# A change to a kernel

A Trainium2 kernel in Tile. Each change is traced through the code before it is run; then its result is given, and at the end why.

## The inputs

From the reference program:

~~~python
D_MODEL = 1024
BATCH = 1
SEQ = 1024
DEPTH = 2
N_MIXERS = 2
CONV_WIDTH = 31
POOL_WINDOWS = (2, 4, 8, 16)
N_POOL_GROUPS = len(POOL_WINDOWS)
POOL_GROUP_DIM = D_MODEL // N_POOL_GROUPS
D_FF = ((8 * D_MODEL // 3 + 255) // 256) * 256
N_ADA = 6
EPS = 1e-6
N_CONV_LAYERS = (DEPTH + 1) // 2
N_POOL_LAYERS = DEPTH // 2
kernel_name = "hybrid_conformer_conv_multiscale_pool_trunk"
_drawn_inputs = setup_inputs
def setup_inputs(seed: int = 0) -> dict:
    key = jax.random.key(seed)
    ks = iter(jax.random.split(key, 32))
    D, F = D_MODEL, D_FF
    nrm = lambda shape, s: jax.random.normal(next(ks), shape, jnp.float32) * s
    return {
        "x": nrm((BATCH, SEQ, D), 1.0),
        "c": nrm((BATCH, D), 1.0),
        "ada_w": nrm((DEPTH, D, N_ADA * D), 0.5 * D ** -0.5),
        "ada_b": nrm((DEPTH, N_ADA * D), 0.01),
        "norm_mix_g": 1.0 + nrm((DEPTH, D), 0.02),
        "norm_ffn_g": 1.0 + nrm((DEPTH, D), 0.02),
        "conv_w1": nrm((N_CONV_LAYERS, D, 2 * D), D ** -0.5),
        "conv_b1": nrm((N_CONV_LAYERS, 2 * D), 0.01),
        "conv_wdw": nrm((N_CONV_LAYERS, CONV_WIDTH, D), CONV_WIDTH ** -0.5),
        "conv_bdw": nrm((N_CONV_LAYERS, D), 0.01),
        "conv_ln_g": 1.0 + nrm((N_CONV_LAYERS, D), 0.02),
        "conv_ln_b": nrm((N_CONV_LAYERS, D), 0.01),
        "conv_w2": nrm((N_CONV_LAYERS, D, D), D ** -0.5),
        "conv_b2": nrm((N_CONV_LAYERS, D), 0.01),
        "pool_w": nrm((N_POOL_LAYERS, N_POOL_GROUPS, POOL_GROUP_DIM, POOL_GROUP_DIM), POOL_GROUP_DIM ** -0.5),
        "pool_ls": 1.0 + nrm((N_POOL_LAYERS, D), 0.02),
        "ffn_w_gate": nrm((DEPTH, D, F), D ** -0.5),
        "ffn_w_up": nrm((DEPTH, D, F), D ** -0.5),
        "ffn_w_down": nrm((DEPTH, F, D), F ** -0.5),
        "final_g": 1.0 + nrm((D,), 0.02),
    }
def setup_inputs(seed=0):
    import zlib
    import numpy as np
    out = dict(_drawn_inputs(seed))
    spreads = {}
    factors = {'ada_b': 2.817,
     'norm_mix_g': 3.078,
     'norm_ffn_g': 2.879,
     'conv_b1': 8.0,
     'conv_bdw': 5.308,
     'conv_ln_g': 3.871,
     'conv_ln_b': 8.0,
     'conv_b2': 5.964,
     'pool_ls': 4.758,
     'final_g': 2.836}
    for name, (base, spread) in spreads.items():
        noise = np.random.default_rng([zlib.crc32(name.encode()), seed]).standard_normal(out[name].shape)
        drawn = base * np.exp(spread * noise) if base else spread * noise
        out[name] = __import__('jax').numpy.asarray(drawn.astype(out[name].dtype))
    for name, factor in factors.items():
        out[name] = (out[name] * factor).astype(out[name].dtype)
    return out
~~~

## The kernel

This version passes the check below. Parts that the changes do not touch are left out, as marked.

~~~python
# ... lines 1 to 3 stand in the diff
from concourse import mybir
from concourse.masks import make_identity
from concourse._compat import with_exitstack
F32 = mybir.dt.float32
F32R = mybir.dt.float32r
I32 = mybir.dt.int32
AF = mybir.ActivationFunctionType
ALU = mybir.AluOpType
MUL, ADD, SUB = ALU.mult, ALU.add, ALU.subtract
P = 128
D = 1024
S = 1024
KT = D // P
F = 2816
NF = F // P
DEPTH = 2
CW = 31
HALO = CW - 1
WINDOWS = (2, 4, 8, 16)
# ... lines 23 to 38 stand in the diff
    ("ada_b", DEPTH * 6 * KT), ("norm_mix_g", DEPTH * KT), ("norm_ffn_g", DEPTH * KT),
    ("conv_b1", 2 * KT), ("conv_bdw", KT), ("conv_ln_g", KT), ("conv_ln_b", KT), ("conv_b2", KT),
    ("c", KT), ("pool_ls", KT), ("final_g", KT), ("conv_wdw", CW * KT),
):
    _COLS[_name] = _n
    _n += _w
NVEC = _n
class Chunk:
    def __init__(self, i):
        self.i = i
        self.t0, self.n, nb = CHUNKS[i]
# ... lines 50 to 73 stand in the diff
@with_exitstack
def trunk(ctx, tc, xT, c, vec, ada, adan, w1, w2, wgu, wdn, wpl, out):
    nc = tc.nc
    ctx.enter_context(tc.manual_schedule(engines={mybir.EngineType.PE}))
    clock = {"PE": 0.0, "V": 0.0, "G": 0.0, "S": 0.0}
    V_ = Engine(nc.vector, "V", clock, PRICES["V"], lambda i: order(i))
    G_ = Engine(nc.gpsimd, "G", clock, PRICES["G"], lambda i: order(i))
    S_ = Engine(nc.scalar, "S", clock, PRICES["S"], lambda i: order(i))
# ... lines 82 to 84 left out
    edge = mybir.DependencyInfo(mybir.DependencyClass.NoSync, mybir.DependencyReason.DATA)
    def matmul(out, lhsT, rhs, start, stop):
        n = out.shape[-1]
        clock["PE"] += n / 2400 * (1 if rhs.dtype == F32R else 4) + 0.0025
        last_mm[0] = nc.tensor.matmul(out, lhsT, rhs, start=start, stop=stop).ins.name
    def order(ins):
        if behind[0] and last_mm[0] is not None:
            tc.add_manual_dep(ins.ins, last_mm[0], edge, reason="behind the products")
        return ins
    class Dma:
# ... lines 95 to 100 stand in the diff
        return V_ if v <= g else G_
    cst = ctx.enter_context(tc.tile_pool(name="cst", bufs=1))
    slots = ctx.enter_context(tc.tile_pool(name="slots", bufs=2 * KT))
    wts = ctx.enter_context(tc.tile_pool(name="wts", bufs=W_BUFS))
    raws = ctx.enter_context(tc.tile_pool(name="raws", bufs=4))
    tmp = ctx.enter_context(tc.tile_pool(name="tmp", bufs=2))
    ps = ctx.enter_context(tc.tile_pool(name="ps", bufs=4, space=bass.MemoryType.PSUM))
    uid = [0]
    def nm(s):
        uid[0] += 1
        return f"{s}_{uid[0]}"
    tasks = []
    forced = [False]
# ... lines 114 to 119 left out
    def pace(ahead=AHEAD):
        for t in [t for t in tasks if t.urgent or getattr(t, "free", False)]:
            while step(t, "V"):
                pass
        moved = True
        while moved and tasks:
            moved = False
            for e in "VG":
                if clock[e] < clock["PE"] + ahead:
                    moved = any(step(t, e) for t in list(tasks)) or moved
    def finish(*these):
        forced[0] = True
        for t in these:
            while not t.done:
                e = "V" if clock["V"] <= clock["G"] else "G"
                o = "VG"[e == "V"]
                if not any(step(q, e) for q in [t] + tasks) and not any(step(q, o) for q in [t] + tasks):
                    raise RuntimeError("nothing moves")
                clock["PE"] = max(clock["PE"], min(clock["V"], clock["G"]))
        forced[0] = False
    class Task:
        def __init__(self, gen, urgent=False, at=None):
            self.gen, self.done, self.urgent, self.until, self.mark = gen, False, urgent, 0.0, None
            tasks.insert(0 if urgent else len(tasks) if at is None else at, self)
        def step(self, e):
            if e != "V" or self.done or clock["PE"] < self.until and not forced[0]:
                return False
            try:
                if self.mark is None:
                    self.mark = clock["PE"] - V_.spent
                said = next(self.gen)
                if said == "wait":
                    return False
                if said == "load":
                    self.until = clock["PE"] + LOAD
                elif said is not None:
                    self.until = (self.mark + V_.spent if self.urgent else clock["V"]) + DELAY[said]
                    self.mark = None
            except StopIteration:
                self.done = True
                tasks.remove(self)
            return True
    chunks = A, B = [Chunk(0), Chunk(1)]
    TMPW = max(nb for _, _, nb in CHUNKS)
    def slot(ch, name, dt=F32R):
        return slots.tile([P, ch.n], dt, tag=f"s{ch.i}", name=nm(name))
    def wslot(ch, name, dt=F32):
        return slots.tile([P, ch.width], dt, tag=f"u{ch.i}", name=nm(name), bufs=KT)
    def bank(name):
        return ps.tile([P, 512], F32, tag="mm", name=nm(name))
    def two_banks(name):
        return ps.tile([P, 2, 512], F32, tag="ca", name=nm(name), bufs=2)
    alt = [0]
# ... lines 173 to 179 stand in the diff
    def temp(n, name="t", bufs=4):
        t = tmp.tile([P, TMPW], F32, tag=name, name=nm(name), bufs=bufs)
        return t[:, :n]
    def wide(ap, ch):
        return ap if len(ch.subs) == 1 else ap.rearrange("p (a b) -> p a b", a=len(ch.subs))
    def pwide(b, ch):
        return b[:, 0, : ch.n] if len(ch.subs) == 1 else b[:, : len(ch.subs), : ch.subs[0][1]]
    cact = cst.tile([P, D], F32, name="cact")
# ... lines 188 to 198 stand in the diff
    for t in range(PHALO):
        G_.memset(recip[:, t : t + 1], 1.0 / (t + 1))
    ccols = cst.tile([P, KT, 32], F32, name="ccols")
    halves = cst.tile([P, 2], F32, name="halves")
    G_.memset(ccols, 0.0)
    G_.memset(halves, 0.0)
    for g in range(4):
        G_.memset(halves[32 * g : 32 * g + 1, g // 2 : g // 2 + 1], 1.0)
    def V(name, j, n=1):
        b = _COLS[name] + j
        return vecs[:, b : b + n]
    mod = cst.tile([P, DEPTH * 6 * KT], F32, name="mod")
    scale_m = cst.tile([P, DEPTH * KT], F32, name="scale_m")
    scale_f = cst.tile([P, DEPTH * KT], F32, name="scale_f")
    gate_m = cst.tile([P, DEPTH * KT], F32, name="gate_m")
    gate_f = cst.tile([P, DEPTH * KT], F32, name="gate_f")
    uhalo = cst.tile([P, KT, HALO], F32, name="uhalo")
    phalo = uhalo[:, :, :PHALO]
    st = {}
    def ada_dot(w, l, j, k):
        b = (l * 6 + j) * KT + k
        V_.scalar_tensor_tensor(w, w, 1.0, cact, op0=MUL, op1=MUL, accum_out=mod[:, b : b + 1])
    def ada_task(l, j):
        def gen():
            def load(k):
                w = raws.tile([P, D], F32, tag="raw", name=nm("adaw"))
                sync.dma_start(w, ada[(l * 6 + j) * KT + k])
                return w
# ... lines 227 to 235 left out
    def ada_post(l, j, k, n, eng):
        b = (l * 6 + j) * KT + k
        m = mod[:, b : b + n]
        eng.tensor_tensor(m, m, V("ada_b", b, n), op=ADD)
        ada_gains(l, j, k, n, eng)
    def ada_gains(l, j, k, n, eng):
# ... lines 242 to 244 left out
        if j in (1, 4):
            dst, g = (scale_m, "norm_mix_g") if j == 1 else (scale_f, "norm_ffn_g")
            dst = dst[:, lk : lk + n]
            eng.tensor_scalar(dst, m, 1.0, None, op0=ADD)
            eng.tensor_tensor(dst, dst, V(g, lk, n), op=MUL)
        elif j in (2, 5):
            dst = (gate_m if j == 2 else gate_f)[:, lk : lk + n]
# ... lines 252 to 254 left out
    def ada_columns(j):
        acc = None
        for q in range(KT // 2):
            ws = []
            for k in (2 * q, 2 * q + 1):
                w = raws.tile([P, D], F32, tag="raw", name=nm("adan"))
# ... lines 261 to 263 left out
            acc = bank("ada") if acc is None else acc
# ... lines 265 to 273 left out
        yield "spread"
        cols = bank("adac")
        for i in range(4):
            matmul(cols[:, 2 * i : 2 * i + 2], rows[i // 2][:, i % 2 * P : i % 2 * P + P], halves, start=True, stop=True)
        m = mod[:, j * KT : (j + 1) * KT]
        V_.tensor_tensor(m.rearrange("p (h i) -> p h i", h=2), cols[:, :KT].rearrange("p (i h) -> p h i", h=2),
                         V("ada_b", j * KT, KT).rearrange("p (h i) -> p h i", h=2), op=ADD)
        ada_gains(0, j, 0, KT, G_)
# ... lines 282 to 291 stand in the diff
        return wt
    def products(outs, wt, k, act, subs, first, last):
        wk = slice(k * P, (k + 1) * P)
        for i, (wp, a) in enumerate(((0, 0), (0, 1), (1, 0))):
            for b, (o, n) in zip(outs, subs):
# ... lines 297 to 304 stand in the diff
        for _ in range(3):
            V_.tensor_tensor(t, y, y, op=MUL)
            yield
            V_.scalar_tensor_tensor(t, t, -0.5, v, op0=MUL, op1=MUL)
            yield
            V_.scalar_tensor_tensor(y, t, 1.5, y, op0=ADD, op1=MUL)
# ... lines 311 to 334 stand in the diff
        yield "stats"
        b = bank("var")
        matmul(b[:, :n], ones, acc, start=True, stop=True)
# ... lines 338 to 343 stand in the diff
            if acc is None:
                acc = temp(n, "acc", 2)
                S_.activation(acc, s, AF.Square)
            else:
                sq = temp(n)
                S_.activation(sq, s, AF.Square)
                V_.tensor_tensor(acc, acc, sq, op=ADD)
            yield
        return acc
    def xsub(ch, k, o, n):
        return x[ch.i][k][:, o : o + n]
    def rms(ch, s, keep=False):
        o, n = ch.subs[s]
        acc = yield from sum_sq([xsub(ch, k, o, n) for k in range(KT)], n)
        return (yield from mean_rsqrt(acc, n, ch, keep))
    def now(gen):
        while True:
            try:
                next(gen)
            except StopIteration as e:
                return e.value
    def modulated(ch, l, ffn, h, s, rstd, k):
        o, n = ch.subs[s]
        lk = l * KT + k
        t = temp(n)
        sc = (scale_f if ffn else scale_m)[:, lk : lk + 1]
        sh = shift(l, 3 if ffn else 0, k)
        V_.scalar_tensor_tensor(t, xsub(ch, k, o, n), sc, rstd, op0=MUL, op1=MUL)
# ... lines 372 to 385 stand in the diff
    def run_units(cap):
        queue = [w for ws, _ in units for w in ws]
        loaded = []
        used = [0]
        def ahead(free):
            while queue and len(loaded) + used[0] - free < cap:
                loaded.append(load_weight(queue.pop(0)))
                if len(loaded) > 1:
                    break
        for ws, emit in units:
            def take():
                ahead(0)
                used[0] += 1
                return loaded.pop(0)
# ... lines 400 to 403 left out
    def conv_u(ch, p):
        u = st["u", ch.i, p] = wslot(ch, "u")
        if ch.i == 0:
            G_.memset(u[:, :HALO], 0.0)
        else:
            G_.tensor_copy(u[:, :HALO], uhalo[:, p, :])
        return u
    def conv_glu(ch, p, s, ba, bg):
        u = st["u", ch.i, p]
        o, n = ch.subs[s]
        sg = temp(n)
        S_.activation(sg, bg[:, :n], AF.Sigmoid, bias=V("conv_b1", KT + p))
# ... lines 416 to 435 stand in the diff
            self.next, self.acc, self.part, self.busy = 0, None, None, 0
            tasks.append(self)
        def step(self, e):
            ch, p = self.ch, self.p
            n = ch.n
            u = st["u", ch.i, p]
            w = lambda j: V("conv_wdw", j * KT + p)
            if self.done:
                return False
            if self.next < CW - 1:
# ... lines 446 to 454 left out
                if e == "V":
                    src = wide(u[:, j : j + n], ch)
# ... lines 457 to 474 left out
                return False
            if self.part is not None:
                V_.tensor_tensor(self.acc, wide(self.part, ch), self.acc, op=ADD)
            d = wide(u[:, HALO : HALO + n], ch)
            V_.scalar_tensor_tensor(d, d, w(CW - 1), self.acc, op0=MUL, op1=ADD)
            self.done = True
            tasks.remove(self)
# ... lines 482 to 487 stand in the diff
            acc = temp(n, "acc", 2)
            for k in range(1, KT):
                while not (st["taps", ch.i][k - 1] and st["taps", ch.i][k]):
                    yield "wait"
                V_.tensor_tensor(acc, vs[s][0] if k == 1 else acc, vs[s][k], op=ADD)
                yield
# ... lines 494 to 506 stand in the diff
                sw = temp(n)
                S_.activation(sw, vs[s][k], AF.Silu, bias=V("conv_ln_b", k), scale=V("conv_ln_g", k))
                hi, lo = hv[k][0][:, o : o + n], hv[k][1][:, o : o + n]
                S_.copy(hi, sw)
# ... lines 511 to 528 stand in the diff
            if ch.i == 0:
                G_.memset(hp[k][:, :PHALO], 0.0)
            else:
                G_.tensor_copy(hp[k][:, :PHALO], phalo[:, k, :])
        for s, (o, n) in enumerate(ch.subs):
            rstd = yield from rms(ch, s, True)
            for k in range(KT):
# ... lines 536 to 543 left out
    def pool_mixed(ch, k):
# ... lines 545 to 548 left out
        bufs = [raws.tile([P, D], F32, tag="raw", name=nm("win")) for _ in range(2 if w > 2 else 1)]
        cur, have, i = h, 1, 0
        while have < w:
            first = PHALO - (w - 2 * have)
# ... lines 553 to 563 left out
        hi, lo = st["mx", ch.i, k] = slot(ch, "mxhi"), slot(ch, "mxlo")
# ... lines 565 to 567 left out
    def pool_out(ch, l, pair):
        def emit(take):
            wt = take()
            for gi in range(2):
                g = pair * 2 + gi
                for m in range(2):
                    d = g * 2 + m
                    b, both = outputs("y", len(ch.subs), True)
                    for kk in range(2):
                        products([b[s][:, :n] for s, (_, n) in enumerate(ch.subs)], wt, (gi * 2 + kk) * 2 + m,
                                 st["mx", ch.i, g * 2 + kk], ch.subs, kk == 0, kk == 1)
                    update(ch, d, b, both, gate_m, l)
                pace()
        unit(emit, wpl[pair])
    def update(ch, d, b, both, gate, l):
        gate = gate[:, l * KT + d : l * KT + d + 1]
        if both is not None:
            xs = wide(x[ch.i][d], ch)
            V_.scalar_tensor_tensor(xs, pwide(both, ch), gate, xs, op0=MUL, op1=ADD)
        else:
# ... lines 588 to 606 stand in the diff
                S_.activation(t, outs[0][s], AF.Silu)
                V_.tensor_tensor(t, t, outs[1][s], op=MUL)
# ... lines 609 to 661 stand in the diff
        t = two_banks("first")
        fb += [t[:, 0], t[:, 1]]
    ada_m = ada.rearrange("(l j k) p d -> l k p j d", l=DEPTH, j=6)
# ... lines 665 to 678 stand in the diff
                matmul(fb[q][:, : A.n], wt[:, wp, wq], h_a[k][a], start=k == 0 and i == 0, stop=k == KT - 1 and i == 2)
        if k == KT - 3:
            x_after = last_mm[0]
    for e in clock:
        clock[e] = max(clock.values())
    for k in range(KT):
        d = nc.sync.dma_start(x[1][k], xT[:, k, B.t0 : B.t0 + B.n])
        tc.add_manual_dep(d.ins, x_after, edge, reason="after what the start needs")
# ... lines 687 to 690 left out
    T = {}
    def put(name, gen, urgent=False):
        def emit(take):
            T[name] = Task(gen(), urgent)
        unit(emit)
    def need(*names):
        unit(lambda take: finish(*(T[n] for n in names)))
    def taps(ch, *ps):
        def emit(take):
            for p in ps:
                T["taps", ch.i, p] = Taps(ch, p)
        unit(emit)
    def ada_put(l, *js):
        def emit(take):
            for j in js:
                T["ada", l, j] = ada_task(l, j)
        unit(emit)
    def ada_first(take):
        def gen():
            for j in (2, 3, 4, 5):
                yield from ada_columns(j)
# ... lines 712 to 735 stand in the diff
    fa = ffn(A, 0, False)
# ... lines 737 to 748 stand in the diff
            yield from pool_mixed(ch, k)
    def with_pool(us, ch, at, out_at):
        for i, (e, ws) in enumerate(us):
            if i == at:
                if ch.i == 0:
                    need(("ada", 1, 0), ("ada", 1, 1), ("ada", 1, 2))
                put(("pool", ch.i), lambda: pool(ch))
            if i == out_at:
                need(("pool", ch.i))
                for q in range(2):
                    pool_out(ch, 1, q)
                put(("nf", ch.i), lambda: norm(ch, 1, True, ("hn", ch.i), True))
            unit(e, *ws)
        need(("nf", ch.i))
        unit(lambda take: st.__setitem__(("h", ch.i), st["hn", ch.i]))
    fb_ = ffn(B, 0, True)
# ... lines 765 to 779 stand in the diff
    import concourse.bacc as _bacc
    from concourse.bass_utils import run_bass_kernel_spmd as _run
    A = lambda a: np.ascontiguousarray(np.asarray(a))
    rows = lambda a: np.asarray(a).reshape(-1, P)
    vec = np.concatenate([rows(v) for v in (
        ada_b, norm_mix_g, norm_ffn_g, conv_b1, conv_bdw, conv_ln_g, conv_ln_b, conv_b2, c, pool_ls, final_g, conv_wdw)])
    def tiles(w, f):
# ... lines 787 to 798 left out
        "w2": A(tiles(np.asarray(conv_w2)[0], KT)),
# ... lines 800 to 804 left out
    feed, args = {}, []
    for name, a in arrays.items():
        feed[f"in_{name}_dram"] = a
        args.append(nc.dram_tensor(f"in_{name}_dram", a.shape, mybir.dt.from_np(a.dtype), kind="ExternalInput").ap())
    args.append(nc.dram_tensor("out_0_dram", (P, KT, S), F32, kind="ExternalOutput").ap())
# ... lines 810 to 812 left out
    got = np.asarray(r.results[0]["out_0_dram"])
    return np.ascontiguousarray(got.transpose(2, 1, 0)).reshape(1, S, D)
~~~

## The check

Each version is built for the chip and then run in the instruction-level simulator with its race detector on. The run must end, and the outputs must be finite and agree with the reference within bounds. A version can fail by a data race, a semaphore race, a deadlock, NaN or inf, wrong values, a read of memory that it has not written, or a refusal by the build. The simulator fills memory that was never written with NaN and refuses most reads of bytes that still belong to an earlier tile. Tile gives a tile its slot at its first write; tiles of one tag take their slots in the order in which the code first writes them, while other ready work may be reordered; a deadlock over slots is found when the kernel is built. The race detector takes semaphore waits and drains, with what follows from them, as order. Queue order serves between TensorE's matmuls and transposes, except in the row-tile case below; on another engine it does not order a compute instruction's write after an earlier compute instruction's read, whatever the distance. It also counts as data races, when nothing orders them, two engines on one PSUM bank and 32-partition quadrant, reads included; two matmuls from different row tiles of one tiling mode into one bank and quadrant; and two Pool instructions in which different Q7 cores both read or both write the same 16 partitions, the cores being counted from each operand's start partition. A wait on an engine's compute instruction covers its earlier compute instructions. Most reads of SBUF or PSUM bytes last written under another tensor's name are refused, padding included.

## Change 1, to the kernel above

~~~diff
--- before.py
+++ after.py
@@ -1,3 +1,4 @@
+import math
 from contextlib import ExitStack, contextmanager
 import concourse.bass as bass
 import concourse.tile as tile
@@ -23,16 +24,19 @@
 PHALO = max(WINDOWS) - 1
 EPS = 1e-6
 CHUNKS = ((0, 416, 416), (416, 608, 304))
+CENTRED = (0, 2, 3, 1, 5, 6, 4, 7)
+ENDS = ((0, 352), (352, 256))
 GROUP = 3
 W_BUFS = 6
-HOLD = 2
+HOLD = 1
 FIRST = 3
-HOLD_LN = 2
-OUT_B = 4
+SHARE = 1
+HOLD_LN = 0
+OUT_B = 2
 LOAD = 6.0
-AHEAD = 1.5
+AHEAD = 3
 LATER = 300
-DELAY = {"stats": 2.0, "spread": 1.5}
+DELAY = {"stats": 3, "spread": 1.5}
 _COLS = {}
 _n = 0
 for _name, _w in (
@@ -50,24 +54,24 @@
         self.subs = [(o, nb) for o in range(0, self.n, nb)]
         self.width = HALO + self.n
 PRICES = {
-    "V": {"": (0.065, 0.00106)},
-    "G": {"": (0.065, 0.00225), "tensor_scalar": (0.06, 0.0014), "memset": (0.06, 0.0), "tensor_copy": (0.1, 0.0)},
-    "S": {"": (0.11, 0.00083)},
+    "V": {"": (0.07, 0.00104, 0.06)},
+    "G": {"": (0.15, 0.0021, 0.06), "tensor_scalar": (0.2, 0.0009, 0.06), "memset": (0.06, 0.0, 0.0), "tensor_copy": (0.2, 0.0, 0.0)},
+    "S": {"": (0.1, 0.00083, 0.09)},
 }
 class Engine:
     def __init__(self, eng, key, clock, prices, order):
         self.eng, self.key, self.clock, self.prices, self.order = eng, key, clock, prices, order
         self.spent = 0.0
-    def price(self, name, n):
-        fixed, each = self.prices.get(name, self.prices[""])
-        return fixed + n * each
+    def price(self, name, n, scalars=0):
+        fixed, each, scalar = self.prices.get(name, self.prices[""])
+        return fixed + n * each + scalars * scalar
     def __getattr__(self, name):
         def issue(out, *args, **kw):
-            n = 1
-            for d in out.shape[1:]:
-                n *= d
-            self.clock[self.key] = max(self.clock[self.key], self.clock["PE"]) + self.price(name, n)
-            self.spent += self.price(name, n)
+            n = math.prod(out.shape[1:])
+            scalars = sum(1 for a in (*args, *kw.values()) if n > 1 and hasattr(a, "shape") and a.shape[-1] == 1)
+            cost = self.price(name, n, scalars)
+            self.clock[self.key] = max(self.clock[self.key], self.clock["PE"]) + cost
+            self.spent += cost
             self.last = self.order(getattr(self.eng, name)(out, *args, **kw))
             return self.last
         return issue
@@ -95,6 +99,12 @@
         def dma_start(self, *a):
             return order(nc.sync.dma_start(*a))
     sync = Dma()
+    last_load = [None]
+    def load_next(dst, src):
+        d = nc.sync.dma_start(dst, src)
+        if last_load[0] is not None:
+            tc.add_manual_dep(d.ins, last_load[0], edge, reason="loads in order")
+        last_load[0] = d.ins.name
     def either(n):
         now = clock["PE"]
         v, g = (max(clock[e], now) + engines[e].price("tensor_tensor", n) for e in "VG")
@@ -173,7 +183,7 @@
     def outputs(name, count, spread):
         if spread:
             alt[0] += count
-            if count == 2 and alt[0] % 4 == 0 or count == 1 and alt[0] % 8 in (0, 1, 2, 3) and False:
+            if count == 2 and alt[0] % 4 == 0:
                 b = two_banks(name)
                 return [b[:, 0], b[:, 1]], b
         return [bank(name) for _ in range(count)], None
@@ -188,11 +198,11 @@
     vecs = cst.tile([P, NVEC], F32, name="vecs")
     x = [[cst.tile([P, ch.n], F32, name=f"x_{ch.i}_{k}") for k in range(KT)] for ch in chunks]
     for k in range(KT):
-        eng = nc.sync if k % 2 == 0 else nc.scalar
-        eng.dma_start(x[0][k], xT[:, k, 0 : A.n])
-    nc.scalar.dma_start(cact, c[0:1, :].broadcast_to([P, D]))
+        load_next(x[0][k], xT[:, k, 0 : A.n])
+    load_next(cact, c[0:1, :].broadcast_to([P, D]))
     ones = cst.tile([P, P], F32, name="ones")
     V_.memset(ones, 1.0 / D)
+    S_.activation(tmp.tile([P, 16], F32, tag="col0", name="first_act", bufs=1)[:, 0:1], ones[:, 0:1], AF.Silu)
     ident = cst.tile([P, P], F32, name="ident")
     make_identity(nc, ident)
     recip = cst.tile([P, PHALO], F32, name="recip")
@@ -282,10 +292,10 @@
     def shift(l, j, k):
         b = (l * 6 + j) * KT + k
         return mod[:, b : b + 1]
-    def load_weight(src, n=D):
+    def load_weight(src, n=D, load=nc.sync.dma_start):
         raw = raws.tile([P, D], F32, tag="raw", name=nm("raw"))[:, :n]
         dst = raw if len(src.shape) == 2 else raw.rearrange("p (a b) -> p a b", a=src.shape[1])
-        nc.sync.dma_start(dst, src)
+        load(dst, src)
         wt = wts.tile([P, 2, D], F32R, tag="w", name=nm("w"))
         S_.copy(wt[:, 0, :n], raw)
         either(n).tensor_tensor(wt[:, 1, :n], raw, wt[:, 0, :n].bitcast(F32), op=SUB)
@@ -297,8 +307,8 @@
                 matmul(b, wt[:, wp, wk], act[a][:, o : o + n], start=first and i == 0, stop=last and i == 2)
     def rsqrt(v, n, y=None, t=None):
         if y is None:
-            y = temp(n, "ny", 1)
-            t = tmp.tile([P, B.subs[0][1]], F32, tag="nt", name=nm("nt"), bufs=1)
+            y = temp(n, "ny", 2)
+            t = temp(n, "ny", 2)
         V_.tensor_scalar(y.bitcast(I32), v.bitcast(I32), 1, None, op0=ALU.logical_shift_right)
         V_.tensor_scalar(y.bitcast(I32), y.bitcast(I32), -1, 0x5F3759DF, op0=MUL, op1=ADD)
         yield
@@ -311,24 +321,31 @@
             yield
         return y
     def mean_rsqrt_columns(acc, n, keep):
-        size = max(d for d in range(1, P + 1) if n % d == 0)
+        size = columns_of(n)
         count = n // size
         yield "stats"
         b = bank("var")
         for i in range(count):
             matmul(b[:size, i : i + 1], acc[:, i * size : (i + 1) * size], ones[:, 0:1], start=True, stop=True)
-        v, y, t = (tmp.tile([P, 16], F32, tag=f"col{i}", name=nm("col"), bufs=1)[:size, :count] for i in range(3))
+        v = tmp.tile([P, 16], F32, tag="col0", name=nm("col"), bufs=1)[:size, :count]
         V_.tensor_scalar(v, b[:size, :count], EPS, None, op0=ADD)
+        r = yield from rsqrt_spread(v, n)
+        if not keep:
+            return r
+        y = temp(n, "ny", 2)
+        S_.copy(y, r)
+        return y
+    def columns_of(n):
+        return max(d for d in range(1, P + 1) if n % d == 0)
+    def rsqrt_spread(v, n):
+        size, count = v.shape
+        y, t = (tmp.tile([P, 16], F32, tag=f"col{i}", name=nm("col"), bufs=1)[:size, :count] for i in (1, 2))
         yield from rsqrt(v, n, y, t)
         yield "spread"
         r = bank("rstd")
         for i in range(count):
             matmul(r[:, i * size : (i + 1) * size], y[:, i : i + 1].broadcast_to([size, P]), ident[:size, :size], start=True, stop=True)
-        if not keep:
-            return r[:, :n]
-        y = temp(n, "ny", 1)
-        S_.copy(y, r[:, :n])
-        return y
+        return r[:, :n]
     def mean_rsqrt(acc, n, ch, keep=False, short=False):
         if ch.i == 0 or short:
             return (yield from mean_rsqrt_columns(acc, n, keep))
@@ -338,6 +355,18 @@
         V_.tensor_scalar(acc, b[:, :n], EPS, None, op0=ADD)
         yield
         return (yield from rsqrt(acc, n))
+    class Squares:
+        def __init__(self, ch):
+            self.ch, self.accs = ch, [None] * len(ch.subs)
+        def add(self, s, k):
+            o, n = self.ch.subs[s]
+            if self.accs[s] is None:
+                self.accs[s] = temp(n, "acc", 2)
+                S_.activation(self.accs[s], xsub(self.ch, k, o, n), AF.Square)
+            else:
+                sq = temp(n)
+                S_.activation(sq, xsub(self.ch, k, o, n), AF.Square)
+                V_.tensor_tensor(self.accs[s], self.accs[s], sq, op=ADD)
     def sum_sq(srcs, n):
         acc = None
         for s in srcs:
@@ -372,14 +401,23 @@
         hi, lo = h[k][0][:, o : o + n], h[k][1][:, o : o + n]
         S_.activation(hi, t, AF.Identity, bias=sh)
         V_.scalar_tensor_tensor(lo, t, sh, hi.bitcast(F32), op0=ADD, op1=SUB)
-    def norm(ch, l, ffn, key, keep=False):
+    def norm(ch, l, ffn, key, keep=False, squares=None):
         h = [(slot(ch, "hhi"), slot(ch, "hlo")) for _ in range(KT)]
+        st[key] = h
+        if squares is not None:
+            rstds = []
+            for s, (o, n) in enumerate(ch.subs):
+                rstds.append((yield from mean_rsqrt(squares.accs[s], n, ch, len(ch.subs) > 1, True)))
+            for k in range(KT):
+                for s in range(len(ch.subs)):
+                    modulated(ch, l, ffn, h, s, rstds[s], k)
+                    yield
+            return
         for s in range(len(ch.subs)):
             rstd = yield from rms(ch, s, keep)
             for k in range(KT):
                 modulated(ch, l, ffn, h, s, rstd, k)
                 yield
-        st[key] = h
     units = []
     def unit(emit, *weights):
         units.append((weights, emit))
@@ -416,20 +454,29 @@
         V_.scalar_tensor_tensor(u[:, HALO + o : HALO + o + n], ba[:, :n], V("conv_b1", p), sg, op0=ADD, op1=MUL)
         if ch.i == 0 and s == len(ch.subs) - 1:
             G_.tensor_copy(uhalo[:, p, :], u[:, ch.n : ch.n + HALO])
-    def conv_in(ch, p):
+    def conv_in(*todo):
         def emit(take):
-            conv_u(ch, p)
-            wts = []
-            for s, sub in enumerate(ch.subs):
+            got = {}
+            for each in todo:
+                if each is None:
+                    finish(T["norm_b"])
+                    continue
+                ch, p, s = each
+                if s == 0:
+                    conv_u(ch, p)
+                wts = got.setdefault(p, [])
                 b = [bank("a"), bank("g")]
                 for i in range(2):
-                    if s == 0:
+                    if len(wts) == i:
                         wts.append(take())
                     for k in range(KT):
-                        products([b[i][:, : sub[1]]], wts[i], k, st["h", ch.i][k], [sub], k == 0, k == KT - 1)
+                        products([b[i][:, : ch.subs[s][1]]], wts[i], k, st["h", ch.i][k], [ch.subs[s]], k == 0, k == KT - 1)
                     pace()
                 conv_glu(ch, p, s, *b)
-        unit(emit, w1[p, 0], w1[p, 1])
+                if ch.i == 0:
+                    T["taps", 0, p] = Taps(A, p)
+        tiles = list(dict.fromkeys(e[1] for e in todo if e))
+        unit(emit, *[w1[p, i] for p in tiles for i in range(2)])
     class Taps:
         def __init__(self, ch, p):
             self.ch, self.p, self.done, self.urgent = ch, p, False, False
@@ -482,6 +529,26 @@
             left = st["taps", ch.i]
             left[p] = True
             return True
+    def centred(vs, mean, n):
+        held = temp(n, "ny", 2)
+        S_.copy(held, mean)
+        size = columns_of(n)
+        banks = [bank("var") for _ in range(n // size)]
+        for k in range(KT):
+            if k % 3 == 1:
+                G_.tensor_tensor(vs[k], vs[k], held, op=SUB)
+            else:
+                V_.tensor_tensor(vs[k], vs[k], mean, op=SUB)
+        for i, k in enumerate(CENTRED):
+            sq = temp(n)
+            S_.activation(sq, vs[k], AF.Square)
+            for q, b in enumerate(banks):
+                matmul(b[:size, 0:1], sq[:, q * size : (q + 1) * size], ones[:, 0:1], start=i == 0, stop=i == KT - 1)
+        v = tmp.tile([P, 16], F32, tag="col0", name=nm("col"), bufs=1)[:size, : len(banks)]
+        for q, b in enumerate(banks):
+            V_.tensor_scalar(v[:, q : q + 1], b[:size, 0:1], EPS, None, op0=ADD)
+        st["var"] = v
+        yield
     def layer_norm_silu(ch):
         vs = [[st["u", ch.i, k][:, HALO + o : HALO + o + n] for k in range(KT)] for o, n in ch.subs]
         for s, (o, n) in enumerate(ch.subs):
@@ -494,13 +561,19 @@
             yield "stats"
             b = bank("mean")
             matmul(b[:, :n], ones, acc, start=True, stop=True)
-            for k in range(KT):
-                V_.tensor_tensor(vs[s][k], vs[s][k], b[:, :n], op=SUB)
-                yield
+            if ch.i == 0:
+                yield from centred(vs[s], b[:, :n], n)
+            else:
+                for k in range(KT):
+                    V_.tensor_tensor(vs[s][k], vs[s][k], b[:, :n], op=SUB)
+                    yield
         hv = None
         for s, (o, n) in enumerate(ch.subs):
-            acc = yield from sum_sq(vs[s], n)
-            rstd = yield from mean_rsqrt(acc, n, ch)
+            if ch.i == 0:
+                rstd = yield from rsqrt_spread(st["var"], n)
+            else:
+                acc = yield from sum_sq(vs[s], n)
+                rstd = yield from mean_rsqrt(acc, n, ch)
             hv = hv or [(slot(ch, "vhi"), slot(ch, "vlo")) for _ in range(KT)]
             for k in range(KT):
                 V_.tensor_tensor(vs[s][k], vs[s][k], rstd, op=MUL)
@@ -511,18 +584,28 @@
                 either(n).tensor_tensor(lo, sw, hi.bitcast(F32), op=SUB)
                 yield
         st["v", ch.i] = hv
-    def conv_out(ch, d):
-        def emit(take):
-            wt = take()
-            b, _ = outputs("y", len(ch.subs), False)
-            for k in range(KT):
-                products([b[s][:, :n] for s, (_, n) in enumerate(ch.subs)], wt, k, st["v", ch.i][k], ch.subs, k == 0, k == KT - 1)
+    def conv_out(ch, squares):
+        def done(d, b):
             for s, (o, n) in enumerate(ch.subs):
                 t = temp(n)
                 S_.activation(t, b[s][:, :n], AF.Identity, bias=V("conv_b2", d))
                 xs = xsub(ch, d, o, n)
                 V_.scalar_tensor_tensor(xs, t, gate_m[:, d : d + 1], xs, op0=MUL, op1=ADD)
-        unit(emit, w2[d])
+                squares.add(s, d)
+        def emit_of(ds):
+            def emit(take):
+                wts = [take() for _ in ds]
+                bs = [[bank("y") for _ in ch.subs] for _ in ds]
+                for k in range(KT):
+                    for wt, b in zip(wts, bs):
+                        products([b[s][:, :n] for s, (_, n) in enumerate(ch.subs)], wt, k, st["v", ch.i][k], ch.subs, k == 0, k == KT - 1)
+                    if len(ds) > 1:
+                        pace()
+                for d, b in zip(ds, bs):
+                    done(d, b)
+            return emit
+        for ds in [(0, 1), *((d,) for d in range(2, KT))]:
+            unit(emit_of(ds), *[w2[d] for d in ds])
     def pool_h(ch, l):
         hp = st["hp", ch.i] = [wslot(ch, "hp") for _ in range(KT)]
         for k in range(KT):
@@ -588,19 +671,26 @@
             for s, (o, n) in enumerate(ch.subs):
                 xs = xsub(ch, d, o, n)
                 V_.scalar_tensor_tensor(xs, b[s][:, :n], gate, xs, op0=MUL, op1=ADD)
-    def ffn_p1(ch, l, f, pick):
+    def ffn_p1(ch, l, f, pick, first):
         def emit(take):
             h = st["h", ch.i]
             outs = []
             for name in ("gate", "up"):
                 b, _ = outputs(name, len(ch.subs), pick)
                 outs.append([b[s][:, :n] for s, (_, n) in enumerate(ch.subs)])
-            for o in outs:
-                wt = take()
+            if first:
+                wts = [take(), take()]
                 for k in range(KT):
-                    products(o, wt, k, h[k], ch.subs, k == 0, k == KT - 1)
-                    if k % 4 == 3:
-                        pace()
+                    for o, wt in zip(outs, wts):
+                        products(o, wt, k, h[k], ch.subs, k == 0, k == KT - 1)
+                    pace()
+            else:
+                for o in outs:
+                    wt = take()
+                    for k in range(KT):
+                        products(o, wt, k, h[k], ch.subs, k == 0, k == KT - 1)
+                        if k % 4 == 3:
+                            pace()
             hi, lo = st["g", ch.i, f] = wslot(ch, "ghi", F32R), wslot(ch, "glo", F32R)
             for s, (o, n) in enumerate(ch.subs):
                 t = temp(n)
@@ -609,53 +699,100 @@
                 S_.copy(hi[:, o : o + n], t)
                 either(n).tensor_tensor(lo[:, o : o + n], t, hi[:, o : o + n].bitcast(F32), op=SUB)
         return emit, (wgu[l, f, 0], wgu[l, f, 1])
-    def ffn_p2(ch, l, fs, pick, by_sub=False):
+    def ffn_p2(ch, l, fs, pick):
         def emit(take):
             wd = [take() for _ in fs]
             gs = [st.pop(("g", ch.i, f)) for f in fs]
-            for subs in [[sub] for sub in ch.subs] if by_sub else [ch.subs]:
-                for d in range(KT):
-                    b, both = outputs("dn", len(subs), pick)
-                    for i, (g, wt) in enumerate(zip(gs, wd)):
-                        products([b[s][:, :n] for s, (_, n) in enumerate(subs)], wt, d, g, subs, i == 0, i == len(gs) - 1)
-                    if by_sub:
-                        xs = xsub(ch, d, *subs[0])
-                        V_.scalar_tensor_tensor(xs, b[0][:, : subs[0][1]], gate_f[:, l * KT + d : l * KT + d + 1], xs, op0=MUL, op1=ADD)
-                    else:
-                        update(ch, d, b, both, gate_f, l)
-                    pace()
+            for d in range(KT):
+                b, both = outputs("dn", len(ch.subs), pick)
+                for i, (g, wt) in enumerate(zip(gs, wd)):
+                    products([b[s][:, :n] for s, (_, n) in enumerate(ch.subs)], wt, d, g, ch.subs, i == 0, i == len(gs) - 1)
+                update(ch, d, b, both, gate_f, l)
+                pace()
         return emit, tuple(wdn[l, f] for f in fs)
-    def ffn(ch, l, pick, by_sub=False):
+    def ffn(ch, l, pick, at_end=False):
         us, pend = [], None
-        for g0 in range(0, NF, GROUP):
-            fs = list(range(g0, min(g0 + GROUP, NF)))
+        ends = [NF - n for n in range(0, NF, GROUP)][::-1]
+        if NF % GROUP == 1:
+            ends[0] += 1
+        for f0, f1 in zip([0] + ends, ends):
+            fs = list(range(f0, f1))
             for i, f in enumerate(fs):
-                us.append(ffn_p1(ch, l, f, pick))
+                us.append(ffn_p1(ch, l, f, pick, l == 0 and f == 0))
                 if i == 0 and pend is not None:
                     us.append(pend)
-            pend = ffn_p2(ch, l, fs, pick, by_sub and fs[-1] == NF - 1)
+            last = at_end and fs[-1] == NF - 1
+            pend = ending(ch, l, fs) if last else ffn_p2(ch, l, fs, pick)
         us.append(pend)
         return us
-    def final(ch, last=False):
-        accs = []
+    def ending(ch, l, fs):
+        def scaled(k, o, n, rstd, eng):
+            xs = xsub(ch, k, o, n)
+            eng.tensor_tensor(xs, xs, rstd, op=MUL)
+            (nc.scalar if k % 2 else nc.sync).dma_start(out[:, k, ch.t0 + o : ch.t0 + o + n], xs)
+        def normed(o, n, acc, last):
+            steps = mean_rsqrt_columns(acc, n, not last)
+            for said in steps:
+                if said in ("stats", "spread"):
+                    yield
+                if said == "spread":
+                    break
+            for k in range(KT):
+                S_.activation(xsub(ch, k, o, n), xsub(ch, k, o, n), AF.Copy, scale=V("final_g", k))
+            r = now(steps)
+            if last:
+                held = temp(n, "ny", 2)
+                S_.copy(held, r)
+            for k in range(KT):
+                if k % 3 == 2:
+                    scaled(k, o, n, held if last else r, G_)
+                else:
+                    scaled(k, o, n, r, V_)
+                if not last and k % 2:
+                    yield
+        def emit(take):
+            wd = [take() for _ in fs]
+            gs = [st.pop(("g", ch.i, f)) for f in fs]
+            behind_it = iter(())
+            for s, (o, n) in enumerate(ENDS):
+                acc = temp(n, "acc", 2)
+                for d in range(KT):
+                    b = bank("dn")
+                    for i, (g, wt) in enumerate(zip(gs, wd)):
+                        products([b[:, :n]], wt, d, g, [(o, n)], i == 0, i == len(gs) - 1)
+                    xs = xsub(ch, d, o, n)
+                    V_.scalar_tensor_tensor(xs, b[:, :n], gate_f[:, l * KT + d : l * KT + d + 1], xs, op0=MUL, op1=ADD)
+                    sq = temp(n) if d else acc
+                    S_.activation(sq, xs, AF.Square)
+                    if d:
+                        V_.tensor_tensor(acc, acc, sq, op=ADD)
+                    if d > 0:
+                        next(behind_it, None)
+                    pace()
+                for _ in behind_it:
+                    pass
+                behind_it = normed(o, n, acc, s == len(ENDS) - 1)
+                next(behind_it)
+            for _ in behind_it:
+                pass
+        return emit, tuple(wdn[l, f] for f in fs)
+    def final(ch):
         for s, (o, n) in enumerate(ch.subs):
             acc = yield from sum_sq([xsub(ch, k, o, n) for k in range(KT)], n)
-            rstd = yield from mean_rsqrt(acc, n, ch, True, last)
+            rstd = yield from mean_rsqrt(acc, n, ch, True, True)
             for k in range(KT):
                 xs = xsub(ch, k, o, n)
-                if last and k % 3 == 2:
-                    G_.tensor_scalar(xs, xs, V("final_g", k), 0.0, op0=MUL, op1=ADD)
-                    G_.tensor_tensor(xs, xs, rstd, op=MUL)
-                else:
-                    V_.scalar_tensor_tensor(xs, xs, V("final_g", k), rstd, op0=MUL, op1=MUL)
-                (nc.scalar if last and k % 2 else nc.sync).dma_start(out[:, k, ch.t0 + o : ch.t0 + o + n], xs)
+                V_.scalar_tensor_tensor(xs, xs, V("final_g", k), rstd, op0=MUL, op1=MUL)
+                nc.sync.dma_start(out[:, k, ch.t0 + o : ch.t0 + o + n], xs)
                 yield
     acc = now(sum_sq([x[0][k] for k in range(KT)], A.n))
     S_.activation(cact, cact, AF.Silu)
-    nc.scalar.dma_start(vecs, vec)
+    load_next(vecs, vec)
     S_.activation(ccols[:, :, 0], V("c", 0, KT), AF.Silu)
+    scale_b = cst.tile([P, KT], F32, name="scale_b")
+    G_.tensor_scalar(scale_b, V("ada_b", KT, KT), 1.0, None, op0=ADD)
     rstd_a = now(mean_rsqrt(acc, A.n, A, True))
-    rstd_last = S_.last.ins.name
+    rstd_last = V_.last.ins.name
     h_a = st["h", 0] = [(slot(A, "hhi"), slot(A, "hlo")) for _ in range(KT)]
     fb = [bank("first") for _ in range(4)]
     for _ in range(FIRST - 2):
@@ -665,14 +802,17 @@
     w1k = w1[0:FIRST].rearrange("a b p (k m) -> k p (a b) m", k=KT)
     for k in range(KT):
         w = wts.tile([P, 2, D], F32, tag="w", name=nm("adaw"))
-        nc.sync.dma_start(w, ada_m[0, k][:, 0:2, :])
-        for j in range(2):
+        load_next(w, ada_m[0, k][:, 0:2, :])
+        for j in (1, 0):
             ada_dot(w[:, j], 0, j, k)
             if k > 0:
                 tc.add_manual_dep(V_.last.ins, rstd_last, edge, reason="behind the first norm")
-            ada_post(0, j, k, 1, G_)
+            if j == 1:
+                V_.tensor_scalar(scale_m[:, k : k + 1], mod[:, KT + k : KT + k + 1], scale_b[:, k : k + 1], V("norm_mix_g", k), op0=ADD, op1=MUL)
+            else:
+                V_.tensor_tensor(mod[:, k : k + 1], mod[:, k : k + 1], V("ada_b", k), op=ADD)
         modulated(A, 0, False, h_a, 0, rstd_a, k)
-        wt = load_weight(w1k[k], 2 * FIRST * P)
+        wt = load_weight(w1k[k], 2 * FIRST * P, load_next)
         for q in range(2 * FIRST):
             wq = slice(q * P, (q + 1) * P)
             for i, (wp, a) in enumerate(((0, 0), (0, 1), (1, 0))):
@@ -712,24 +852,32 @@
         T["ada0"] = Task(gen(), False, 0)
         T["ada0"].free = True
     unit(ada_first)
-    unit(lambda take: T.__setitem__("norm_b", Task(norm(B, 0, False, ("h", 1)), False, 0)))
+    def norm_first():
+        squares = Squares(B)
+        for k in range(KT):
+            for s in range(len(B.subs)):
+                squares.add(s, k)
+                yield
+        yield from norm(B, 0, False, ("h", 1), squares=squares)
+    unit(lambda take: T.__setitem__("norm_b", Task(norm_first(), False, 0)))
     taps(A, *range(FIRST))
-    for p in range(FIRST, KT):
-        conv_in(A, p)
-        taps(A, p)
+    for p in range(FIRST, KT - 1 - SHARE):
+        conv_in((A, p, 0))
+    some = range(KT - 1 - SHARE, KT)
+    conv_in(*[(A, p, 0) for p in some], None, *[(B, p, s) for s in range(2) for p in some])
     put("ln_a", lambda: layer_norm_silu(A), True)
-    need("norm_b")
-    for p in range(KT - HOLD - HOLD_LN):
-        conv_in(B, p)
+    rest = list(range(KT - 1 - SHARE))
+    for p in rest[: len(rest) - HOLD - HOLD_LN]:
+        conv_in((B, p, 0), (B, p, 1))
     unit(lambda take: finish(*(T["taps", 0, p] for p in range(KT))))
-    for p in range(KT - HOLD - HOLD_LN, KT - HOLD):
-        conv_in(B, p)
+    for p in rest[len(rest) - HOLD - HOLD_LN : len(rest) - HOLD]:
+        conv_in((B, p, 0), (B, p, 1))
     need("ln_a", "ada0")
-    for d in range(KT):
-        conv_out(A, d)
-    unit(lambda take: T.__setitem__("norm_a", Task(norm(A, 0, True, ("h", 0)), True)))
-    for p in range(KT - HOLD, KT):
-        conv_in(B, p)
+    sq_a = Squares(A)
+    conv_out(A, sq_a)
+    unit(lambda take: T.__setitem__("norm_a", Task(norm(A, 0, True, ("h", 0), squares=sq_a), True)))
+    for p in rest[len(rest) - HOLD :]:
+        conv_in((B, p, 0), (B, p, 1))
     need("norm_a")
     taps(B, *range(KT))
     put("ln_b", lambda: layer_norm_silu(B))
@@ -737,12 +885,12 @@
     for i, (e, ws) in enumerate(fa):
         if i == len(fa) - OUT_B:
             need("ln_b")
-            for d in range(KT):
-                conv_out(B, d)
-            unit(lambda take: T.__setitem__("norm_bf", Task(norm(B, 0, True, ("h", 1)), True)))
+            ada_put(1, 0, 1, 2)
+            sq_b = Squares(B)
+            conv_out(B, sq_b)
+            unit(lambda take: T.__setitem__("norm_bf", Task(norm(B, 0, True, ("h", 1), squares=sq_b), True)))
         unit(e, *ws)
     need("norm_bf")
-    ada_put(1, 0, 1, 2)
     def pool(ch):
         yield from pool_h(ch, 1)
         for k in range(KT):
@@ -765,15 +913,12 @@
     ada_put(1, 3, 4, 5)
     with_pool(fb_, A, 3, 14)
     with_pool(ffn(A, 1, True), B, 2, 16)
-    last = ffn(B, 1, True, by_sub=True)
+    last = ffn(B, 1, True, at_end=True)
     for i, (e, ws) in enumerate(last):
-        if i == len(last) - 1:
-            put("final_b", lambda: final(B, True), True)
         if i == 2:
             put("final_a", lambda: final(A))
         unit(e, *ws)
     run_units(W_BUFS)
-    finish(*list(tasks))
 def kernel(x, c, ada_w, ada_b, norm_mix_g, norm_ffn_g, conv_w1, conv_b1, conv_wdw, conv_bdw, conv_ln_g,
            conv_ln_b, conv_w2, conv_b2, pool_w, pool_ls, ffn_w_gate, ffn_w_up, ffn_w_down, final_g):
     import numpy as np
~~~

### Trace

1. The hunks in order.
- `import math`; constants `CENTRED`, `ENDS`, `SHARE`, `HOLD` 1, `HOLD_LN` 0, `OUT_B` 2, `AHEAD` 3; `PRICES` and `Engine.price` (pacing, and the engine that `either` picks).
- `load_next`: chains SP loads by NoSync edges; `x[0]`, `cact`, `vecs`, `adaw` and the first `w1k` loads use it.
- `outputs`: a dead clause removed.
- `first_act`: a Silu into tag `col0`.
- `rsqrt`: `y` and `t` both on tag `ny`, 2 bufs; tag `nt` removed.
- `mean_rsqrt_columns` split into `columns_of` and `rsqrt_spread`.
- `Squares`: tags `acc`, `t`.
- `norm`: `st[key] = h` at the top; a squares path.
- `conv_in(*todo)`: shared weights, Taps created inside.
- `centred`: four "mm" banks, tags `ny`, `col0`, Pool subtraction.
- `conv_out`: pair (0, 1) first, four banks for B.
- `ffn_p1` with `first`; `ffn_p2` without `by_sub`; new grouping; `ending` replaces `final_b`.
- Start: `scale_b`, inline ada for j 1 and 0.
- Unit schedule reordered; `finish(*list(tasks))` removed.

2. `centred`, chunk A. n = 416, `columns_of(416)` = 104 (416 = 4 × 104; 208 exceeds 128). So `banks` holds 4 tiles of tag "mm", whose pool has `bufs=4`. The mean bank `b` is also "mm". Do five tiles need to live at once? Readers of `mean` are `S_.copy(held, mean)` and the V subtractions for k = 0, 2, 3, 5, 6. These depend on nothing the var matmuls produce. TensorE order: mean matmul, then var q = 0..3 for i = 0. The fourth var bank waits for the release of the mean bank, which follows the subtraction for k = 6. Those subtractions are traced ahead of everything that needs the var banks. `pace()` can run this from inside `conv_in` for B, where bank "a" is written and not yet read by `conv_glu`.

3. That overlap, followed. `ln_a` is urgent, so `pace` steps it on every call. The next unit is `conv_in((B, p, 0), (B, p, 1))` for p in `rest[:5]` = 0..4. In `emit`: `b = [bank("a"), bank("g")]`, then for i = 0 the 8 × 3 products into "a", `pace()`, then i = 1 into "g", `pace()`, then `conv_glu(ch, p, s, *b)`. Both `pace()` calls come before `conv_glu`, the sole reader of "a" and "g". At the first call "a" is held. At the second both are held.

4. When does `centred` start? `layer_norm_silu` yields "stats", and `step` sets `self.until = self.mark + V_.spent + DELAY["stats"]`. The task resumes when `clock["PE"] >= until` at a `pace()`, or inside a forced `finish`. On resuming it emits the mean matmul and all of `centred` up to its single `yield`, in one step.
Case inside `pace()` after i = 0: "a" holds one slot. Var banks q = 0, 1, 2 take the other three once the mean bank is free. The matmul for q = 3, i = 0 needs a fourth slot. Slots free only by: "a", read by `conv_glu`, whose `sg` needs bank "g", whose matmuls sit behind on TensorE under `manual_schedule(engines={PE})` and come later in the first-write order of tag "mm"; or var banks, read only after i = 7, behind the stalled matmul. No slot can free: a cycle.
Case after i = 1: "a" and "g" are complete on TensorE, and `conv_glu` is traced later. Tile may reorder ready ScalarE and VectorE work, so `conv_glu` could run and free both. `sg = temp(n)` is tag `t`, first written after the eight `sq` tiles of `centred`. With 4 bufs, sq 0 is held until its q = 3 matmul; sq 1..3 fill the tag; sq 4 waits, and `sg` waits behind it. "a" and "g" stay held, mean plus var q0 fill the rest, q1 takes the mean slot, q2 stalls. Again a cycle.

5. Does `ln_a` reach that point inside a `pace()` of `conv_in`? It first waits for `st["taps", 0][k]` of all eight k. Taps for A are 8 × 31 operations of 416 columns: about 0.56 µs each on V, about 1.0 µs on G, so roughly 248 / (1.8 + 1.0) ≈ 89 µs of joint clock, beside `norm_b` (forced) and ada work. TensorE clock, float32r: 24 products × 2 halves × 0.176 = 8.4 µs per A tile, 48 × 2 × 0.129 = 12.4 µs per B tile. Units: A p = 3..7 give 42 µs, B p = 6, 7 give 25 µs, B p = 0..4 give 62 µs: 129 µs, plus `ada_columns` matmuls. VectorE also carries `load_weight` subtractions (about 1.1 µs each, 24 of them, shared with G), `conv_glu` products, `norm_b` (16 × 2 × 0.44 plus squares, about 22 µs) and window limits. The sum lies near 129 µs, so the arithmetic does not settle it. If taps end only in `finish(*(T["taps", 0, p]...))`, then `ln_a` is stepped there only when the tap task `t` refuses a step, and `need("ln_a", "ada0")` follows directly because `rest[5:5]` is empty. In that case `centred` runs between units with no "mm" bank held, and step 2 closes it. The tap loop, lines 446 to 474, is left out. `HOLD_LN = 0` places `finish` and `need` back to back, which fits taps ending there, but steps 4's cycle stays possible.

6. Operands in `centred`. `G_.tensor_tensor(vs[k], vs[k], held)` is all SBUF, all from partition 0. ScalarE's `S_.copy(held, mean)` and VectorE's reads share one bank; Tile serialises same-bank pairs of two engines within a tensor. Each var bank has its own group with `start=i == 0`. Only `[:104, 0:1]` is written and read.

7. Tag `ny`, 2 bufs. `norm_first`: B has two subs, `keep` true, `short` true: two `y` tiles live, 2 slots. `columns_of(304)` = 76, count 4. `rsqrt` for B takes `y` and `t`; in `ln_b` sub 0's `y` is read by eight multiplies, and sub 1 needs both slots after those reads, which are traced earlier. `ln_b` runs beside `ffn(A, 0)`; `norm_a` uses `keep` false. `pool_h` for B, s = 1, waits on reads traced earlier; lines 536 to 543 are left out. `final(A)` holds `y` across yields while the pool is done.

8. `st[key] = h` early. `norm_bf` overwrites `st["h", 1]` at `len(fa) - 2`, after all B conv units. `norm_a` sets `st["h", 0]`; `need("norm_a")` precedes use. B's `conv_in` follows `finish(T["norm_b"])` at the `None` entry.

9. Start. `scale_m[:, k]` = (mod + ada_b + 1) × g, with `scale_b` from `vecs`, written before. Shift gets its bias. Two fp32 pointer scalars are legal. `rstd_a` is a kept `ny` copy, so the four "first" banks fit.

10. `conv_out` B: 4 banks held across `pace()`. Live tasks: `ada_task` (1, 0..2), dots on VectorE by the printed lines; `ln_b` finished. For A, 2 banks, with no live task. `ffn` groups: 22 % 3 = 1, ends 2, 4, 7, ..., 22; units 22 + 8 = 30, so indices 14 and 16 exist.

11. `ending`. 352 + 256 = 608. `columns_of(352)` = 88, `columns_of(256)` = 128. Part 0 has stats, spread and three further yields; trips d = 1..7 consume them. `y` for 352 fits `TMPW` 416. `final_g` is applied once, after squares. With the last `finish` gone, `final_a` must finish through `pace()` over about 27 units; the leftover is about 40 steps, ample.

12. Weighing. No fault is certain. The largest is the slot cycle of step 4, possible if `centred` resumes inside a `conv_in` pace; the build would report a deadlock. It is closed only if taps end in the `finish` that `need("ln_a", "ada0")` follows directly. The forecast is a pass, with deadlock the runner-up.

Verdict before the run: it passes the check (chance of passing: 57 in 100).

### Result

The version deadlocked.

~~~text
DeadlockException: Deadlock detected!
Tile w_472_2721 (needed by I-2722, InstTensorCopy from kernel.py::75) is waiting for a slot of tag 'w' of pool 'wts' (bufs=6); all of that tag's slots are held by w_370_2144, w_375_2153, w_399_2336, w_404_2345, w_437_2589, w_439_2594.
Tile raw_488_2832 (needed by I-2833, InstDMACopy from kernel.py::298) is waiting for a slot of tag 'raw' of pool 'raws' (bufs=4); all of that tag's slots are held by raw_471_2719, raw_473_2724, raw_478_2760, raw_483_2796.
Tile t_428_2542 (needed by I-2543, InstActivation from kernel.py::75) is waiting for a slot of tag 't' of pool 'tmp' (bufs=4); all of that tag's slots are held by t_424_2518, t_425_2524, t_426_2530, t_427_2536.
Tile var_422_2508 (needed by I-2522, InstMatmult from kernel.py::93) is waiting for a slot of tag 'mm' of pool 'ps' (bufs=4); all of that tag's slots are held by a_414_2439, g_415_2440, var_420_2506, var_421_2507.
If the tiles on a line above must be live at the same time, raise bufs= for their tag or give some of them another tag.
  line 955, in kernel: with tile.TileContext(nc, schedule_with_timeline_sim=True) as tc:
~~~

## Trying a fix

Step 4, its case after i = 1: a_414 and g_415 await `conv_glu`, var_420 and var_421 fill tag "mm", and var_422 stalls, so t_428 waits behind t_424 to t_427. The "w" and "raw" waits follow. The four sums need banks outside "mm"; "ca" is idle then.

~~~diff
--- before.py
+++ after.py
@@ -534,5 +534,6 @@
         S_.copy(held, mean)
         size = columns_of(n)
-        banks = [bank("var") for _ in range(n // size)]
+        pairs = [two_banks("var") for _ in range(n // size // 2)]
+        banks = [t[:, i] for t in pairs for i in range(2)]
         for k in range(KT):
             if k % 3 == 1:
~~~

For n = 416 two "ca" tiles give four banks, one per sum, each with its own start flag. "mm" then holds at most "a", "g", one ada bank and the mean or rstd bank: four. PSUM stays at eight banks. The start's "ca" tile is read before this, and `outputs` spreads only later. The count is tight if left-out lines hold another bank, and a second fault may have been hidden behind this one. Chance of passing: 77 in 100.

The patched version passed the check.

The run confirms that taking the four sums' banks from "ca" ends the deadlock and hid no second fault; it was not run on a chip. The patch cures the fault and gives up only slots of "ca" that stood free. "The four sums need banks outside 'mm'" goes too far: one summed tile would need a single bank. The forecast's "one ada bank" rests partly on left-out lines. `conv_out` for B also holds four "mm" banks across `pace()`, and it needs no mending while no live task takes one.

## Why change 1 failed

The check's rules decide this: tiles of one tag are first written in code order, and `manual_schedule` keeps TensorE in traced order. `conv_glu`, which reads "a" and "g", needs an `sg` of tag `t`, first written after the `sq` tiles that the stalled matmul holds up, so neither bank is freed. Before the change each statistic in these lines took one "mm" bank, and VectorE adds released each `sq`, so a statistic fitted beside `conv_in`'s two banks.

The build stops at the deadlock, so nothing is simulated. More `bufs` cannot fit: 4 + 2 × 2 = 8 banks, all that the Trainium skill, "PSUM — Partial Sum Buffer", gives.

On a chip. The build stops while the instructions are being ordered, so no program exists and nothing reaches a chip.

The trace in hindsight. Step 4's second case matches the message. The error lies in steps 5 and 12.

Step 5 admitted "the arithmetic does not settle it", then leaned on "`HOLD_LN = 0` places `finish` and `need` back to back". That assumed the constant showed where the taps end. The printed code offered 5 units × 2 subs × 2 = 20 `pace()` calls, each holding "a" or both banks and each able to step the urgent task. No line keeps `centred` out of them. Two cycles, each certain once `centred` resumes there and neither with a closing line, should have led the forecast.

Step 5 also says that between units `centred` runs "with no "mm" bank held". `need("ln_a", "ada0")` allows `ada_first` to be unfinished there, and its "ada" bank may then be held beside the four sums; the lines that would settle this are left out.

Miscounts: step 5's units load 6 + 4 + 10 = 20 weights, not 24. In step 11, part 0 has four further yields (k = 1, 3, 5, 7), not three, and `final(A)` has 28 yields, not about 40.

The trace's other case, after i = 0, is also absent from the patched version, since the var banks no longer come from "mm".

To carry over. When a change makes a paced background task hold more slots of a pool tag at once, add to them the tiles of that tag held at each `pace()` that can resume it. If the sum exceeds `bufs`, the readers of the held tiles need a later matmul or a slot queued behind the stalled tiles, and no line keeps the task out, forecast the deadlock even when the clock arithmetic is undecided.
